# Start of the expert pipeline in the MoE phase: order of transposes, weight splits and products for the first two tiles

A Trainium2 kernel in raw Bass, reviewed for correctness before it was run.

## The reference

~~~python
import math
import jax, jax.numpy as jnp
from jax import lax
import numpy as np
D_MODEL = 1024
BATCH = 1
SEQ = 1024
DEPTH = 2
N_META = 16
N_A_LAYERS = DEPTH // 2
N_B_LAYERS = DEPTH - N_A_LAYERS
SSM_GROUP = 16
SSM_GROUPS = D_MODEL // SSM_GROUP
SSM_STATE = 64
DT_MIN = 1e-3
DT_MAX = 1e-1
HEAD_DIM = 64
N_Q_HEADS = D_MODEL // HEAD_DIM
N_KV_HEADS = 4
GQA_GROUP = N_Q_HEADS // N_KV_HEADS
KV_DIM = N_KV_HEADS * HEAD_DIM
WINDOW = 128
BLOCK = 128
PAD_FRONT = BLOCK - N_META
NEG = -1e30
N_EXPERT_GROUPS = 4
EXPERTS_PER_GROUP = 8
N_EXPERTS = N_EXPERT_GROUPS * EXPERTS_PER_GROUP
TOP_K = 2
D_EXPERT = D_MODEL // 2
MOE_BLOCK = 128
RMS_EPS = 1e-6
kernel_name = 'yoco_s5_swa_sink_hier_moe'
F32 = jnp.float32
def rmsnorm(x, g):
    xf = x.astype(F32)
    y = xf * lax.rsqrt(jnp.mean(xf * xf, axis=-1, keepdims=True) + RMS_EPS)
    return (y * g.astype(F32)).astype(x.dtype)
def s5_mixer(u, a_re, a_im, log_dt, b_re, b_im, c_re, c_im, d_skip, w_glu):
    bsz, L, _ = u.shape
    uf = u.astype(F32)
    ug = uf.reshape(bsz, L, SSM_GROUPS, SSM_GROUP).astype(jnp.complex64)
    lam = lax.complex(a_re.astype(F32), a_im.astype(F32))
    dt = jnp.exp(log_dt.astype(F32))[:, None]
    a_bar = jnp.exp(lam * dt)
    b = lax.complex(b_re.astype(F32), b_im.astype(F32))
    b_bar = ((a_bar - 1.0) / lam)[:, :, None] * b
    bu = jnp.einsum('blgc,gpc->blgp', ug, b_bar)
    a_seq = jnp.broadcast_to(a_bar, bu.shape)
    def combine(e1, e2):
        a1, s1 = e1
        a2, s2 = e2
        return a2 * a1, a2 * s1 + s2
    _, states = lax.associative_scan(combine, (a_seq, bu), axis=1)
    c = lax.complex(c_re.astype(F32), c_im.astype(F32))
    y = jnp.einsum('blgp,gcp->blgc', states, c).real.reshape(bsz, L, D_MODEL)
    z = jax.nn.gelu(y + d_skip.astype(F32) * uf).astype(u.dtype)
    val, gate = jnp.split(z @ w_glu, 2, axis=-1)
    return val * jax.nn.sigmoid(gate)
def to_blocks(t):
    t = jnp.pad(t, ((0, 0), (PAD_FRONT, 0)) + ((0, 0),) * (t.ndim - 2))
    return t.reshape((t.shape[0], t.shape[1] // BLOCK, BLOCK) + t.shape[2:])
def band_keys(tb):
    prev = jnp.pad(tb, ((0, 0), (1, 0), (0, 0), (0, 0), (0, 0)))[:, :-1]
    return jnp.concatenate([prev, tb], axis=2)
def shared_kv(h, w_kv, b_kv):
    bsz, L, _ = h.shape
    k, v = jnp.split(h @ w_kv + b_kv, 2, axis=-1)
    k = k.reshape(bsz, L, N_KV_HEADS, HEAD_DIM)
    v = v.reshape(bsz, L, N_KV_HEADS, HEAD_DIM)
    k_band = band_keys(to_blocks(k))
    v_band = band_keys(to_blocks(v))
    return k_band, v_band, k[:, :N_META], v[:, :N_META]
def swa_sink_attention(h, w_q, b_q, sinks, w_o, b_o, k_band, v_band, k_meta, v_meta):
    bsz, L, _ = h.shape
    q = (h @ w_q + b_q).reshape(bsz, L, N_KV_HEADS, GQA_GROUP, HEAD_DIM)
    qb = to_blocks(q)
    nb = qb.shape[1]
    scale = HEAD_DIM ** -0.5
    s_band = jnp.einsum('bnqkgd,bnskd->bnkgqs', qb, k_band).astype(F32) * scale
    s_meta = jnp.einsum('bnqkgd,bmkd->bnkgqm', qb, k_meta).astype(F32) * scale
    qpos = jnp.arange(nb)[:, None] * BLOCK + jnp.arange(BLOCK)[None, :]
    kpos = jnp.arange(nb)[:, None] * BLOCK - BLOCK + jnp.arange(2 * BLOCK)[None, :]
    diff = qpos[:, :, None] - kpos[:, None, :]
    band_ok = (kpos[:, None, :] >= BLOCK) & (diff >= 0) & (diff < WINDOW)
    mpos = PAD_FRONT + jnp.arange(N_META)
    meta_ok = mpos[None, None, :] <= qpos[:, :, None]
    s_band = jnp.where(band_ok[None, :, None, None], s_band, NEG)
    s_meta = jnp.where(meta_ok[None, :, None, None], s_meta, NEG)
    sink = sinks.astype(F32).reshape(1, 1, N_KV_HEADS, GQA_GROUP, 1, 1)
    sink = jnp.broadcast_to(sink, s_meta.shape[:-1] + (1,))
    probs = jax.nn.softmax(jnp.concatenate([sink, s_meta, s_band], axis=-1), axis=-1)
    p_meta = probs[..., 1:1 + N_META].astype(v_band.dtype)
    p_band = probs[..., 1 + N_META:].astype(v_band.dtype)
    o = (jnp.einsum('bnkgqm,bmkd->bnqkgd', p_meta, v_meta)
         + jnp.einsum('bnkgqs,bnskd->bnqkgd', p_band, v_band))
    o = o.reshape(bsz, nb * BLOCK, D_MODEL)[:, PAD_FRONT:]
    return o @ w_o + b_o
def hier_moe(h, w_grp, b_grp, w_exp, b_exp, w_gate, w_up, w_down):
    bsz, L, D = h.shape
    t = h.reshape(-1, D)
    T = t.shape[0]
    grp_prob = jax.nn.softmax((t @ w_grp + b_grp).astype(F32), axis=-1)
    p_g, g_idx = lax.top_k(grp_prob, 1)
    exp_logits = (t @ w_exp + b_exp).astype(F32).reshape(T, N_EXPERT_GROUPS, EXPERTS_PER_GROUP)
    sel_idx = jnp.broadcast_to(g_idx[:, :, None], (T, 1, EXPERTS_PER_GROUP))
    sel_logits = jnp.take_along_axis(exp_logits, sel_idx, axis=1)[:, 0]
    q_top, e_local = lax.top_k(jax.nn.softmax(sel_logits, axis=-1), TOP_K)
    q_top = q_top / jnp.sum(q_top, axis=-1, keepdims=True)
    gates = p_g * q_top
    experts = g_idx * EXPERTS_PER_GROUP + e_local
    n_assign = T * TOP_K
    flat_e = experts.reshape(-1)
    flat_tok = jnp.repeat(jnp.arange(T), TOP_K)
    flat_gate = gates.reshape(-1)
    order = jnp.argsort(flat_e)
    se = flat_e[order]
    stok = flat_tok[order]
    sgate = flat_gate[order]
    counts = jnp.bincount(flat_e, length=N_EXPERTS)
    padded = (counts + MOE_BLOCK - 1) // MOE_BLOCK * MOE_BLOCK
    pad_end = jnp.cumsum(padded)
    pad_start = pad_end - padded
    start = jnp.cumsum(counts) - counts
    dest = pad_start[se] + jnp.arange(n_assign) - start[se]
    n_rows = (n_assign // MOE_BLOCK + 1 + N_EXPERTS) * MOE_BLOCK
    n_blk = n_rows // MOE_BLOCK
    row_tok = jnp.full((n_rows,), T, dtype=jnp.int32).at[dest].set(stok)
    t_pad = jnp.concatenate([t, jnp.zeros((1, D), t.dtype)], axis=0)
    xb = t_pad[row_tok].reshape(n_blk, MOE_BLOCK, D)
    blk_e = jnp.minimum(jnp.searchsorted(pad_end, jnp.arange(n_blk) * MOE_BLOCK, side='right'),
                        N_EXPERTS - 1)
    def run_block(args):
        xblk, e = args
        hid = jax.nn.silu(xblk @ w_gate[e]) * (xblk @ w_up[e])
        return hid @ w_down[e]
    yb = lax.map(run_block, (xb, blk_e)).reshape(n_rows, D)
    contrib = yb[dest] * sgate[:, None].astype(yb.dtype)
    out = jnp.zeros_like(t).at[stok].add(contrib)
    return out.reshape(bsz, L, D)
def setup_inputs(seed: int = 0) -> dict:
    key = jax.random.key(seed)
    ks = iter(jax.random.split(key, 40))
    nrm = lambda shape, s: jax.random.normal(next(ks), shape, F32) * s
    G, P, C = SSM_GROUPS, SSM_STATE, SSM_GROUP
    a_im0 = jnp.pi * jnp.arange(P, dtype=F32)
    return {
        'x': nrm((BATCH, SEQ, D_MODEL), 1.0),
        'meta_tokens': nrm((N_META, D_MODEL), 1.0),
        'norm_mix': 1.0 + nrm((DEPTH, D_MODEL), 0.02),
        'norm_ffn': 1.0 + nrm((DEPTH, D_MODEL), 0.02),
        'norm_kv': 1.0 + nrm((D_MODEL,), 0.02),
        'norm_final': 1.0 + nrm((D_MODEL,), 0.02),
        'ssm_a_re': -0.5 * jnp.exp(nrm((N_A_LAYERS, G, P), 0.05)),
        'ssm_a_im': a_im0 + nrm((N_A_LAYERS, G, P), 0.01),
        'ssm_log_dt': jax.random.uniform(next(ks), (N_A_LAYERS, G), F32,
                                         minval=math.log(DT_MIN), maxval=math.log(DT_MAX)),
        'ssm_b_re': nrm((N_A_LAYERS, G, P, C), (2 * C) ** -0.5),
        'ssm_b_im': nrm((N_A_LAYERS, G, P, C), (2 * C) ** -0.5),
        'ssm_c_re': nrm((N_A_LAYERS, G, C, P), P ** -0.5),
        'ssm_c_im': nrm((N_A_LAYERS, G, C, P), P ** -0.5),
        'ssm_d': nrm((N_A_LAYERS, D_MODEL), 1.0),
        'ssm_w_glu': nrm((N_A_LAYERS, D_MODEL, 2 * D_MODEL), D_MODEL ** -0.5),
        'w_kv': nrm((D_MODEL, 2 * KV_DIM), D_MODEL ** -0.5),
        'b_kv': nrm((2 * KV_DIM,), 0.01),
        'w_q': nrm((N_B_LAYERS, D_MODEL, D_MODEL), D_MODEL ** -0.5),
        'b_q': nrm((N_B_LAYERS, D_MODEL), 0.01),
        'attn_sinks': nrm((N_B_LAYERS, N_Q_HEADS), 1.0),
        'w_o': nrm((N_B_LAYERS, D_MODEL, D_MODEL), D_MODEL ** -0.5),
        'b_o': nrm((N_B_LAYERS, D_MODEL), 0.01),
        'moe_w_grp': nrm((DEPTH, D_MODEL, N_EXPERT_GROUPS), D_MODEL ** -0.5),
        'moe_b_grp': nrm((DEPTH, N_EXPERT_GROUPS), 0.01),
        'moe_w_exp': nrm((DEPTH, D_MODEL, N_EXPERTS), D_MODEL ** -0.5),
        'moe_b_exp': nrm((DEPTH, N_EXPERTS), 0.01),
        'moe_w_gate': nrm((DEPTH, N_EXPERTS, D_MODEL, D_EXPERT), D_MODEL ** -0.5),
        'moe_w_up': nrm((DEPTH, N_EXPERTS, D_MODEL, D_EXPERT), D_MODEL ** -0.5),
        'moe_w_down': nrm((DEPTH, N_EXPERTS, D_EXPERT, D_MODEL), D_EXPERT ** -0.5),
    }
def reference(x, meta_tokens, norm_mix, norm_ffn, norm_kv, norm_final,
              ssm_a_re, ssm_a_im, ssm_log_dt, ssm_b_re, ssm_b_im, ssm_c_re, ssm_c_im,
              ssm_d, ssm_w_glu, w_kv, b_kv, w_q, b_q, attn_sinks, w_o, b_o,
              moe_w_grp, moe_b_grp, moe_w_exp, moe_b_exp, moe_w_gate, moe_w_up, moe_w_down):
    bsz = x.shape[0]
    meta = jnp.broadcast_to(meta_tokens[None].astype(x.dtype), (bsz, N_META, D_MODEL))
    h = jnp.concatenate([meta, x], axis=1)
    shared = None
    for layer in range(DEPTH):
        if layer < N_A_LAYERS:
            i = layer
            h = h + s5_mixer(rmsnorm(h, norm_mix[layer]), ssm_a_re[i], ssm_a_im[i], ssm_log_dt[i],
                             ssm_b_re[i], ssm_b_im[i], ssm_c_re[i], ssm_c_im[i],
                             ssm_d[i], ssm_w_glu[i])
        else:
            if shared is None:
                shared = shared_kv(rmsnorm(h, norm_kv), w_kv, b_kv)
            j = layer - N_A_LAYERS
            k_band, v_band, k_meta, v_meta = shared
            h = h + swa_sink_attention(rmsnorm(h, norm_mix[layer]), w_q[j], b_q[j], attn_sinks[j],
                                       w_o[j], b_o[j], k_band, v_band, k_meta, v_meta)
        h = h + hier_moe(rmsnorm(h, norm_ffn[layer]), moe_w_grp[layer], moe_b_grp[layer],
                         moe_w_exp[layer], moe_b_exp[layer], moe_w_gate[layer],
                         moe_w_up[layer], moe_w_down[layer])
    h = rmsnorm(h, norm_final)
    return h[:, N_META:]
_drawn_inputs = setup_inputs
def setup_inputs(seed=0):
    import zlib
    import numpy as np
    out = dict(_drawn_inputs(seed))
    spreads = {}
    factors = {'norm_kv': 3.253,
     'norm_final': 7.325,
     'ssm_a_re': 39.04,
     'b_q': 6.917,
     'attn_sinks': 5.462,
     'b_kv': 6.367,
     'b_o': 5.643}
    for name, (base, spread) in spreads.items():
        noise = np.random.default_rng([zlib.crc32(name.encode()), seed]).standard_normal(out[name].shape)
        drawn = base * np.exp(spread * noise) if base else spread * noise
        out[name] = __import__('jax').numpy.asarray(drawn.astype(out[name].dtype))
    for name, factor in factors.items():
        out[name] = (out[name] * factor).astype(out[name].dtype)
    return out
~~~

## The kernel before

This version passed the check below.

Parts that the change does not touch are left out, as marked.

~~~python
import math
from contextlib import ExitStack
import numpy as np
import concourse.bass as bass
from concourse import mybir
F32 = mybir.dt.float32
F32R = mybir.dt.float32r
F16 = mybir.dt.float16
I32 = mybir.dt.int32
U32 = mybir.dt.uint32
ALU = mybir.AluOpType
ACT = mybir.ActivationFunctionType
AX = mybir.AxisListType
D = 1024
SEQ = 1024
N_META = 16
T_ALL = SEQ + N_META
P = 128
DC = D // P
XT = SEQ // P
EPS = 1e-6
G = 64
C = 16
S = 64
J = G // 2
L = 8
NCH = T_ALL // L
BLK = 13
NBLK = NCH // BLK
HW = (2 * L - 1) * C
LOG2E = 1.4426950408889634
LN2_A, LN2_B = 0.693359375, -2.12194440e-4
TWO_PI_A = 6.28125
TWO_PI_B = 2 * math.pi - TWO_PI_A
ROUND = 12582912.0
FACT = [1.0 / math.factorial(n) for n in range(8)]
W_KV = 4
N_YC = 4
RAW_AT = (229344 - 6 * 8192) // 256 * 256
TILE_ORDER = (XT,) + tuple(range(XT))
# ... lines 41 to 49 left out
def semaphore_source(nc, ctx, prefix):
# ... lines 51 to 54 left out
    def sem(name):
        sems.append(nc.alloc_semaphore(name=prefix + name))
# ... lines 57 to 68 left out
def phase_mixer(nc, t):
    NT = XT + 1
    W = BLK - 1
    NH = G // 4
    HB = 4
    NU = J // 2
    NE = J // 4
    JC = J * C
    J8 = J // 4
    CB = DC
    NQ = 4
    QW = D // NQ
    BANKS = 6
    RW = G * NCH
    MR = 2 * N_META
# ... lines 84 to 86 left out
    with ExitStack() as ctx:
        def sb(name, shape, dt=F32):
            return ctx.enter_context(nc.sbuf_tensor("mix_" + name, shape, dt))
# ... lines 90 to 131 left out
        HALF = 4 * RW // 2
# ... lines 133 to 162 left out
        pst = ctx.enter_context(nc.psum_tensor("mix_pst", [P, 2, D], F32))
        psr = ctx.enter_context(nc.psum_tensor("mix_psr", [P, 4, 512], F32))
# ... lines 165 to 402 left out
        def _(dve):
# ... lines 404 to 408 left out
            V = nc.vector
# ... lines 410 to 432 left out
            R = [lam[:, q, :] for q in range(20)]
# ... lines 434 to 519 left out
            for i in range(1, BLK):
                prev = st_a[:, i - 1].rearrange("p e a b -> p (e a) b").unsqueeze(1).to_broadcast([P, 2, 2 * J, NBLK])
                link(V.tensor_tensor(pr1, rot[:, :, :, 0:1].to_broadcast([P, 2, 2 * J, NBLK]), prev, ALU.mult))
                halves = pr1.rearrange("p o a b -> p (o a b)").rearrange("p (x q m) -> p x q m", q=2, m=M1)
                link(V.tensor_tensor(sm1.rearrange("p (x m) -> p x m", m=M1), halves[:, :, 0], halves[:, :, 1], ALU.add))
                place = st_a[:, i].rearrange("p e (o j) b -> p e o (j b)", o=2)
                link(V.tensor_tensor(place, place, sm1.rearrange("p (o e m) -> p e o m", o=2, e=NE), ALU.add))
# ... lines 527 to 529 left out
            for b in range(1, NBLK - 1):
                if b == 5:
                    V.memset(ptiny[:], 0.0).then_inc(carries_begun, 1)
                link(V.tensor_tensor(prc, rot[:, :, :, BLK - 1], carry[:, :, b].unsqueeze(1).to_broadcast([P, 2, 2 * J]),
                                     ALU.mult))
                halves = prc.rearrange("p o a -> p (o a)").rearrange("p (x q j) -> p x q j", q=2, j=4)
                link(V.tensor_tensor(smc.rearrange("p (x j) -> p x j", j=4), halves[:, :, 0], halves[:, :, 1], ALU.add))
                link(V.tensor_tensor(carry.rearrange("p (e o j) b -> p e o j b", o=2, j=4)[:, :, :, :, b + 1],
                                     last_place.rearrange("p e (o j) b -> p e o j b", o=2)[:, :, :, :, b],
# ... lines 539 to 601 left out
        def _(pe):
            T = nc.tensor
# ... lines 604 to 613 left out
            pe.wait_ge(pick_set, 3)
            T.matmul(psr[:, 3, :], pick, g_raw, start=True, stop=True).then_inc(g_mm, 1)
            pe.wait_ge(xn_done, NT)
            for k in range(G // 4):
# ... lines 618 to 623 left out
                if k == 7:
                    pe.wait_ge(c_in, 32)
                    pe.wait_ge(bbar_done, 1)
                    for x in range(2):
                        for a in range(8):
                            for r in range(2):
                                last = T.matmul(psr[rows[r], 2 + x, a * S:(a + 1) * S], c_raw[:, x, a, :],
                                                ident[:].rearrange("p (j r c) -> p r j c", r=2, c=C)[:, r], start=True, stop=True)
                    last.then_inc(c_t, 1)
                    pe.wait_ge(xm2_in, 16 * L)
# ... lines 634 to 640 left out
            for j in range(J + 1):
# ... lines 642 to 649 left out
                if j >= 1:
# ... lines 651 to 654 left out
                    for r in range(2):
                        for q in range(2):
                            last = T.matmul(psr[rows[r], 2 + i % 2, q * NCH:(q + 1) * NCH],
                                            vt[:, i % 2, q * P + r * S:q * P + (r + 1) * S],
                                            uc[:, 2 * i + r, :], start=True, stop=True)
                    last.then_inc(x_mm, 1)
            pe.wait_ge(bbar_done, 1)
            pe.wait_ge(dd_done, 1)
            for u in range(J8):
# ... lines 664 to 667 left out
                for gi in range(4):
                    j = 4 * u + gi
                    for part, (b, ca) in enumerate(((v_re, ca_re), (v_im, ca_ni))):
                        for r in range(2):
                            T.matmul(psr[0:C, (2 * u + r) % 4, gi * P:(gi + 1) * P], b[rows[r], j, 0, :],
                                     ca[rows[r], j, 0:L, :].rearrange("p k c -> p (k c)"),
                                     start=(gi == 0 and part == 0), stop=False)
                for r in range(2):
                    last = T.matmul(psr[0:C, (2 * u + r) % 4, :].rearrange("p (g m) -> p g m", g=4)[:, :, 0:C],
                                    ident[0:C, 0:C], dd[:, h_groups(2 * u + r), :], start=False, stop=True)
                last.then_inc(h_mm, 1)
            def outputs(u):
# ... lines 680 to 682 left out
                for jj in range(2):
                    j = 2 * u + jj
                    out = [psr[:, 2 * (u % 2) + r, jj * NCH:(jj + 1) * NCH] for r in range(2)]
                    for r in range(2):
                        T.matmul(out[r], tm[:, 2 * j + r, 0:P], uc[:, 2 * j + r, :], start=True, stop=False)
                    for part, ca in enumerate((ca_re, ca_ni)):
                        for r in range(2):
                            last = T.matmul(out[r], ca[rows[r], j, 1:, :].rearrange("p k c -> p (k c)"),
                                            st_n[rows[r], 8 * (u // 2) + 4 * part + j % 4, :], start=False, stop=(part == 1))
                last.then_inc(y_mm, 1)
            def to_chunks(v):
# ... lines 694 to 710 left out
            for _ in range(30):
                T.matmul(pst[:, 1, 512:512 + P], ident[:], ident[:], start=True, stop=True)
            pe.wait_ge(tm_in, 32 * L)
            pe.wait_ge(carry_set, 1)
# ... lines 715 to 721 left out
            def products(q, i, c):
                out = acc(q * NT + i)
                zh, zl = z_hi[:, c, i * P:(i + 1) * P], z_lo[:, c, i * P:(i + 1) * P]
                wh, wl = w_hi[q % 2][:, c, :], w_lo[q % 2][:, c, :]
                nc.tensor.matmul(out, zh, wh, start=(c == 0), stop=False)
                nc.tensor.matmul(out, zl, wh, start=False, stop=False)
                return nc.tensor.matmul(out, zh, wl, start=False, stop=(c == DC - 1))
            def meta_products(q):
                out = acc(q * NT + XT)[0:MR, :]
# ... lines 731 to 747 left out
            for q in range(NQ):
# ... lines 749 to 763 left out
                pe.wait_ge(m_lo_done, q + 1)
                T.matmul(acc(q * NT + XT)[0:N_META, :], meta_sum[:, :], m_hi[:, :], start=True, stop=False)
                T.matmul(acc(q * NT + XT)[0:N_META, :], meta_sum[:, :], m_lo[:, :], start=False, stop=True).then_inc(acc_done, 1)
N_GRP = 4
E_GRP = 8
N_EXP = N_GRP * E_GRP
N_LG = N_GRP + N_EXP
F = D // 2
FC = F // P
RT = -(-T_ALL // P)
DH = 64
N_KV = 4
N_HEADS = D // DH
GQA = N_HEADS // N_KV
KV = N_KV * DH
NEG = -1e30
SC_W = N_META + 2 * P
K_META = tuple((3 * m + 1) * P + m * N_META for m in range(3))
K_W = XT * P + len(K_META) * N_META
# ... lines 783 to 789 left out
def projections(nc, t, sb, sem, ident, mhalf, ss, rstd, ps_x, acc):
    NT = XT + 1
    NC = W_KV + DC
# ... lines 793 to 818 left out
    HALVES = ((0, 512), (512, 512))
    REST = (XT * P, N_META)
# ... lines 821 to 851 left out
    def project_pool(pool):
        G_ = nc.gpsimd
# ... lines 854 to 869 left out
    def project_act(act):
        A = nc.scalar
        A.dma_start(bv[:, :], t["b_kv"][KV:].partition_broadcast(P)).then_inc(bias_in, 16)
        A.dma_start(bk[:, :], t["b_kv"][0:KV].rearrange("(c p) -> p c", p=P),
                    allow_slow_non_contiguous=True).then_inc(bias_in, 16)
        A.dma_start(bq[:, :], t["b_q"][0].rearrange("(c p) -> p c", p=P),
                    allow_slow_non_contiguous=True).then_inc(bias_in, 16)
        A.dma_start(g_q[:, :], t["norm_mix"][1].rearrange("(p c) -> p c", c=DC)).then_inc(gain_in, 16)
        def squares(j):
# ... lines 879 to 901 left out
    def project_dve(dve):
        V = nc.vector
# ... lines 904 to 956 left out
    def project_pe(pe):
        T = nc.tensor
# ... lines 959 to 996 left out
def phase_moe(nc, t, layer, out=None):
    NT = XT + 1 if layer == 0 else XT
    last_layer = out is not None
    KC = DC // 2
    FW = FC // 2
    XTR = 2 * T_ALL // P
    TILES = N_EXP + XTR
    NO_ROW = 2047
    PACK = 2048
    ROWS = SEQ + (N_META if layer == 0 else 0)
    XB = 3
    NB = 6
# ... lines 1009 to 1013 left out
    with ExitStack() as ctx:
        def sb(name, shape, dt=F32):
            return ctx.enter_context(nc.sbuf_tensor(f"moe{layer}_{name}", shape, dt))
        def ps(name, banks):
            return ctx.enter_context(nc.psum_tensor(f"moe{layer}_{name}", [P, banks * 512], F32))
# ... lines 1019 to 1109 left out
        EARLY = (5, 6, 7)
# ... lines 1111 to 1119 left out
        def _(sp):
# ... lines 1121 to 1131 left out
            sp.dma_start(b_rt[0:N_GRP, :], t["moe_b_grp"][layer].rearrange("(n o) -> n o", o=1),
                         allow_slow_non_contiguous=True).then_inc(b_rt_in, 16)
            sp.dma_start(b_rt[N_GRP:, :], t["moe_b_exp"][layer].rearrange("(n o) -> n o", o=1),
                         allow_slow_non_contiguous=True).then_inc(b_rt_in, 16)
            for i in range(NT):
                sp.wait_ge(xn_done, i + 1)
# ... lines 1138 to 1144 left out
            n_q = sp.value_load(n_more[0:1, 0:1], min_val=0, max_val=XTR) + N_EXP
            def load_of(k, tile, number):
                expert = sp.value_load(tile_exp[0:1, bass.ds(tile, 1)], min_val=0, max_val=N_EXP - 1)
                for i, kk in enumerate(k):
                    sp.wait_ge(lo_done, number + (i - NB + 1))
                    sp.wait_ge(list_ready, 2)
                    src_e = bass.ds(expert, 1)
# ... lines 1152 to 1155 left out
                    sp.dma_start(raw[:, kk, :].rearrange("p (c f) -> p c f", c=KC if kk < 4 else FW),
                                 src.rearrange("o p c f -> (o p) c f")).then_inc(raw_in[kk], 16)
            with sp.Fori(2, n_q) as e:
                load_of(range(4), e, e * 6)
                load_of(range(4, 6), e - 1, e * 6 + 4)
# ... lines 1161 to 1191 left out
        def _(pool):
            G_ = nc.gpsimd
# ... lines 1194 to 1247 left out
            def gather(index):
                G_.indirect_dma_start(xg[:, :], None, xn_dram[:, :],
                                      bass.IndirectOffsetOnAxis(index.bitcast(U32), 0),
                                      bounds_check=last_x, oob_is_err=False).then_inc(xg_in, 16)
            def scatter(tile, step):
                column(si, idx_out, tile, step)
                G_.indirect_dma_start(y_dram[:, :], bass.IndirectOffsetOnAxis(si[:, :].bitcast(U32), 0),
                                      y[:, :], None,
                                      bounds_check=last_y, oob_is_err=False).then_inc(y_out, 16)
                pool.wait_ge(y_out, tile * 16 + 16)
                G_.tensor_tensor(unit[:, 1:2], mhalf[:, :], mhalf[:, :], ALU.mult).then_inc(y_free, 1)
# ... lines 1259 to 1262 left out
            for tile in range(1, 3):
                pool.wait_ge(xt_mm, tile)
                column(gi, idx_in, tile, tile)
                gather(gi[:, :])
            with pool.Fori(1, n_q - 2) as e:
                pool.wait_ge(xt_mm, e + 2)
                column(gi, idx_in, e + 2, e * 2 + 1)
# ... lines 1270 to 1284 left out
        def _(act):
            A = nc.scalar
# ... lines 1287 to 1294 left out
                if i + 2 < NT:
                    squares(i + 2)
                act.wait_ge(xt_mm_r, i + 1)
                if i >= 2:
                    act.wait_ge(lg_mm, i - 1)
                n = rows(i)
                A.copy(xt_r[:, i % 2, :, 0:n],
                       ps_r[i % 2].rearrange("p (c m) -> p c m", c=DC)[:, :, 0:n]).then_inc(xt_cp_r, 1)
                if i in EARLY:
                    k = EARLY.index(i)
                    act.wait_ge(raw_in[k], 16)
                    A.copy(hi[:, first_pieces(k) % 3, :], raw[:, k, :]).then_inc(hi_done, 3 if k == 0 else 1)
            act.wait_ge(exp_ready, 1)
            A.activation(eg[:, :, :], eg[:, :, :], ACT.Exp).then_inc(exp_done, 1)
            act.wait_ge(exp_ready, 2)
            A.activation(col["e2"][:, :], col["e2"][:, :], ACT.Exp).then_inc(exp_done, 1)
            act.wait_ge(list_ready, 2)
            n_q = act.value_load(n_more[0:1, 0:1], min_val=0, max_val=XTR) + N_EXP
            def split_hi(number, k, loads):
                act.wait_ge(raw_in[k], loads)
                act.wait_ge(w_used, number - 2)
                A.copy(hi[:, slot(number, k), :], raw[:, k, :]).then_inc(hi_done, 1)
            def slot(number, k):
                return number % 3 if isinstance(number, int) else k % 3
            def x_hi_part(e):
                act.wait_ge(xt_mm, e + 1)
                A.copy(x_hi[:, :, :].rearrange("p c m -> p (c m)"), ps_xt[:, :]).then_inc(xt_hi, 1)
            def silu_of(e):
                act.wait_ge(w_used, 4 if isinstance(e, int) and e == 0 else e * 6 + 2)
                A.activation(silu[:, :], ps_g[:, :], ACT.Silu).then_inc(silu_done, 1)
            def hidden_hi_part(e):
                act.wait_ge(ht_mm, e + 1)
                A.copy(h_hi[:, :, :].rearrange("p c m -> p (c m)"), ps_ht[:, :]).then_inc(ht_hi, 1)
            def store_y(e, used):
                act.wait_ge(w_used, used)
                act.wait_ge(y_free, e + 1)
                A.copy(y[:, :], ps_y[:, :]).then_inc(y_done, 1)
            act.wait_ge(x0_mm, 1)
            A.copy(x_hi[:, 0:KC, :].rearrange("p c m -> p (c m)"), ps_xt[:, 0:512]).then_inc(x0_hi, 1)
            act.wait_ge(xt_mm, 1)
            A.copy(x_hi[:, KC:, :].rearrange("p c m -> p (c m)"), ps_xt[:, 512:]).then_inc(xt_hi, 1)
            split_hi(first_pieces(3), 3, 16)
            silu_of(0)
            x_hi_part(1)
            for k in range(3):
                split_hi(6 + k, k, 32)
            hidden_hi_part(0)
            with act.Fori(1, n_q - 1) as e:
                split_hi(e * 6 + 3, 3, e * 16 + 16)
                split_hi(e * 6 + 4, 4, e * 16)
                act.wait_ge(hid_done, e)
                silu_of(e)
                split_hi(e * 6 + 5, 5, e * 16)
                x_hi_part(e + 1)
                for k in range(3):
                    split_hi(e * 6 + 6 + k, k, e * 16 + 32)
                hidden_hi_part(e)
                store_y(e - 1, e * 6 + 6)
            split_hi(n_q * 6 - 3, 3, n_q * 16)
            split_hi(n_q * 6 - 2, 4, n_q * 16 - 16)
            act.wait_ge(hid_done, n_q - 1)
            silu_of(n_q - 1)
            split_hi(n_q * 6 - 1, 5, n_q * 16 - 16)
            for k in range(2):
                act.wait_ge(raw_in[k], n_q * 16 + 16)
                act.wait_ge(w_used, n_q * 6 + k - 2)
                A.copy(hi[:, k, :], raw[:, k, :]).then_inc(hi_done, 1)
            hidden_hi_part(n_q - 1)
            store_y(n_q - 2, n_q * 6)
            if not last_layer:
                for n in range(W_KV):
                    act.wait_ge(gained, n + 1)
                    A.copy(t["w_hi"][:, n], t["w_raw"][:, n]).then_inc(wkv_hi, 1)
            store_y(n_q - 1, n_q * 6 + 2)
            if last_layer:
                for i in range(NT):
                    act.wait_ge(h_new, 2 * (i + 1))
                    if i:
                        act.wait_ge(fin_sq, i)
                    A.activation(xg[:, :], h[:, i, :], ACT.Square, accum_out=ss[:, i:i + 1]).then_inc(fin_sq, 1)
            else:
                project_act(act)
        @block.vector
        def _(dve):
            V = nc.vector
            n_dve = [0]
            def link(ins):
                ins.then_inc(dve_step, 1)
# ... lines 1383 to 1491 left out
            dve.wait_ge(slot_mm, 1)
            table = ps_g[:, 0:TILES]
            link(V.tensor_scalar(row[:, :], table, -1.0, float(NO_ROW), ALU.mult, ALU.add))
            V.scalar_tensor_tensor(idx_in[:, :], table, float(NO_ROW), row[:, :], ALU.add, ALU.min).then_inc(rows_ready, 1)
            V.tensor_scalar(second[:, :], table, 0.0, None, ALU.is_lt)
            link(V.scalar_tensor_tensor(row[:, :], table, float(NO_ROW), row[:, :], ALU.add, ALU.min))
            link(V.scalar_tensor_tensor(idx_out[:, :], row[:, :], 2.0, second[:, :], ALU.mult, ALU.add))
            link(V.tensor_tensor(after[0:1, :, :], incl[0:1, :].unsqueeze(1).to_broadcast([1, XTR, N_EXP]),
                                 iota_t[0:1, 0:XTR].unsqueeze(2).to_broadcast([1, XTR, N_EXP]), ALU.is_le))
            link(V.reduce_sum(second[0:1, 0:XTR], after[0:1, :, :], AX.X))
            V.tensor_copy(tile_exp[0:1, N_EXP:TILES], second[0:1, 0:XTR]).then_inc(list_ready, 1)
            V.tensor_copy(n_more[0:1, :], incl[0:1, N_EXP - 1:N_EXP]).then_inc(list_ready, 1)
            link(V.tensor_scalar(col["tmpc"][:, :], col["e2"][:, :], 1.0, None, ALU.add))
            link(V.reciprocal(col["tmpc"][:, :], col["tmpc"][:, :]))
            link(V.tensor_tensor(gates[:, 0, :], col["pg"][:, :], col["tmpc"][:, :], ALU.mult))
            link(V.tensor_tensor(gates[:, 1, :], gates[:, 0, :], col["e2"][:, :], ALU.mult))
            dve.wait_ge(list_ready, 2)
            n_q = dve.value_load(n_more[0:1, 0:1], min_val=0, max_val=XTR) + N_EXP
            def split_lo(number, k, slot):
                dve.wait_ge(hi_done, number + 1)
                V.tensor_tensor(lo[:, slot, :], raw[:, k, :], hi[:, slot, :].bitcast(F32),
                                ALU.subtract).then_inc(lo_done, 1)
            def x_lo_part(e):
                dve.wait_ge(xt_hi, e + 1)
                V.tensor_tensor(x_lo[:, :, :].rearrange("p c m -> p (c m)"), ps_xt[:, :],
                                x_hi[:, :, :].bitcast(F32).rearrange("p c m -> p (c m)"),
                                ALU.subtract).then_inc(xt_lo, 1)
            def hidden(e):
                dve.wait_ge(silu_done, e + 1)
                dve.wait_ge(w_used, 6 if isinstance(e, int) and e == 0 else e * 6 + 4)
                V.tensor_tensor(hid[:, :], ps_u[:, :], silu[:, :], ALU.mult).then_inc(hid_done, 1)
            def hidden_lo_part(e):
                dve.wait_ge(ht_hi, e + 1)
                V.tensor_tensor(h_lo[:, :, :].rearrange("p c m -> p (c m)"), ps_ht[:, :],
                                h_hi[:, :, :].bitcast(F32).rearrange("p c m -> p (c m)"),
                                ALU.subtract).then_inc(ht_lo, 1)
            for q, (ready, done) in enumerate(((x0_hi, x0_lo), (xt_hi, xt_lo))):
                dve.wait_ge(ready, 1)
                part = slice(KC * q, KC * (q + 1))
                V.tensor_tensor(x_lo[:, part, :].rearrange("p c m -> p (c m)"), ps_xt[:, 512 * q:512 * (q + 1)],
                                x_hi[:, part, :].bitcast(F32).rearrange("p c m -> p (c m)"),
                                ALU.subtract).then_inc(done, 1)
            split_lo(first_pieces(3), 3, first_pieces(3) % 3)
            x_lo_part(1)
            hidden(0)
            for k in range(3):
                split_lo(6 + k, k, k)
            hidden_lo_part(0)
            with dve.Fori(1, n_q - 1) as e:
                for k in (3, 4, 5):
                    split_lo(e * 6 + k, k, k % 3)
                x_lo_part(e + 1)
                dve.wait_ge(ht_mm, e)
                hidden(e)
                for k in range(3):
                    split_lo(e * 6 + 6 + k, k, k)
                hidden_lo_part(e)
            for k in (3, 4, 5):
                split_lo(n_q * 6 - 6 + k, k, k % 3)
            dve.wait_ge(ht_mm, n_q - 1)
            hidden(n_q - 1)
            for k in range(2):
                split_lo(n_q * 6 + k, k, k)
            hidden_lo_part(n_q - 1)
            if not last_layer:
                dve.wait_ge(wkv_in, 16 * (W_KV + 1))
                for n in range(W_KV):
                    V.tensor_tensor(t["w_raw"][:, n], t["w_raw"][:, n], g_kv[:, :].unsqueeze(2).to_broadcast([P, DC, P]),
                                    ALU.mult).then_inc(gained, 1)
                for n in range(W_KV):
                    dve.wait_ge(wkv_hi, n + 1)
                    V.tensor_tensor(t["w_lo"][:, n], t["w_raw"][:, n], t["w_hi"][:, n].bitcast(F32),
                                    ALU.subtract).then_inc(wkv_lo, 1)
                project_dve(dve)
            def final_scale(i):
                if i == 0:
                    dve.wait_ge(gain_in, 16)
                dve.wait_ge(fin_rstd, i + 1)
                V.scalar_tensor_tensor(h[:, i, :], h[:, i, :], rstd[:, i:i + 1], gain[:, :], ALU.mult,
                                       ALU.mult).then_inc(fin_done, 1)
            for i in range(NT if last_layer else 0):
                n = rows(i)
                dve.wait_ge(yc_in[i % NB], 16 * (i // NB + 1))
                for k in range(2):
                    V.scalar_tensor_tensor(h[0:n, i, :], yc[0:n, i % NB, k, :], gates[0:n, k, i:i + 1],
                                           h[0:n, i, :], ALU.mult, ALU.add).then_inc(h_new, 1)
                    dve.wait_ge(h_new, 2 * i + k + 1)
                if last_layer and i >= 2:
                    final_scale(i - 2)
# ... lines 1581 to 1584 left out
        def _(pe):
            T = nc.tensor
            def spare_products(n):
                for _ in range(n):
                    T.matmul(ps_u[:, 0:P], ident[:], ident[:], start=True, stop=True)
            pe.wait_ge(ident_step, 2)
            spare_products(8)
# ... lines 1592 to 1618 left out
                    turn_logits(i - 2)
            tile_logits(NT - 1)
            turn_logits(NT - 2)
            turn_logits(NT - 1)
            pe.wait_ge(consts_set, 3)
            pe.wait_ge(zero_set, 1)
            for k in range(2):
                pe.wait_ge(mask_ready, k + 1)
                for i0, i1, n in ((0, XT, P),) + (((XT, NT, N_META),) if NT > XT else ()):
                    m = msk[0:n, k, i0 * N_EXP:i1 * N_EXP]
                    first, final = k == 0 and i0 == 0, k == 1 and i1 == NT
                    T.matmul(ps_m[:, i0 * N_EXP:i1 * N_EXP], tri[0:n, :], m, start=first, stop=final)
                    last = T.matmul(by_tile[:, i0 + 1:i1 + 1, :], ones[0:n, :],
                                    m.rearrange("p (i e) -> p i e", e=N_EXP), start=first, stop=final)
            last.then_inc(pfx_mm, 1)
            pe.wait_ge(tiles_done, 1)
            for b, ms in enumerate(slot_parts):
                pe.wait_ge(oh_done, b + 1)
                for m in ms:
                    last = T.matmul(ps_g[:, 0:TILES], oh_slot[:, m, :], oh_tile[:, m, :],
                                    start=(m == 0), stop=(m == 2 * NT - 1))
            last.then_inc(slot_mm, 1)
            spare_products(18)
            pe.wait_ge(list_ready, 2)
            n_q = pe.value_load(n_more[0:1, 0:1], min_val=0, max_val=XTR) + N_EXP
            def transpose_x(e, halves=False):
                pe.wait_ge(xg_in, e * 16 + 16)
                for c in range(DC):
                    last = T.transpose(ps_xt[:, c * P:(c + 1) * P],
                                       xg[:, :].rearrange("p (m c) -> p c m", c=DC)[:, c, :], ident[:])
                    if halves and c == KC - 1:
                        last.then_inc(x0_mm, 1)
                last.then_inc(xt_mm, 1)
            def transpose_hidden(e):
                pe.wait_ge(hid_done, e + 1)
                for c in range(FC):
                    last = T.transpose(ps_ht[:, c * P:(c + 1) * P],
                                       hid[:, :].rearrange("p (m c) -> p c m", c=FC)[:, c, :], ident[:])
                last.then_inc(ht_mm, 1)
            def products(out, x_h, x_l, w_h, w_l, first, final):
                T.matmul(out, x_h, w_h, start=first, stop=False)
                T.matmul(out, x_l, w_h, start=False, stop=False)
                return T.matmul(out, x_h, w_l, start=False, stop=final)
            def gate_up(e, number, slots, halves=False):
                if not halves:
                    pe.wait_ge(xt_lo, e + 1)
                for k in range(4):
                    if halves and k < 2:
                        pe.wait_ge((x0_lo, xt_lo)[k], 1)
                    pe.wait_ge(lo_done, number(k) + 1)
                    dst = ps_g if k < 2 else ps_u
                    for c in range(KC):
                        cc = KC * (k % 2) + c
                        last = products(dst[:, :], x_hi[:, cc, :], x_lo[:, cc, :],
                                        hi[:, slots[k], c * F:(c + 1) * F], lo[:, slots[k], c * F:(c + 1) * F],
                                        cc == 0, cc == DC - 1)
                    last.then_inc(w_used, 3 if isinstance(number(k), int) and number(k) == 2 else 1)
            def down(e, number, slots=(1, 2)):
                pe.wait_ge(ht_lo, e + 1)
                for k in range(2):
                    pe.wait_ge(lo_done, number(k) + 1)
                    s = slots[k]
                    for c in range(FW):
                        cc = FW * k + c
                        for half in range(2):
                            w = slice(c * D + 512 * half, c * D + 512 * half + 512)
                            last = products(ps_y[:, 512 * half:512 * half + 512], h_hi[:, cc, :], h_lo[:, cc, :],
                                            hi[:, s, w], lo[:, s, w], cc == 0, cc == FC - 1)
                    last.then_inc(w_used, 1)
            transpose_x(0, halves=True)
            gate_up(0, lambda k: 2 + k, [(2 + k) % 3 for k in range(4)], halves=True)
            transpose_x(1)
            transpose_hidden(0)
            with pe.Fori(1, n_q - 1) as e:
                gate_up(e, lambda k: e * 6 + k, [k % 3 for k in range(4)])
                transpose_x(e + 1)
                down(e - 1, lambda k: e * 6 + 4 + k)
                transpose_hidden(e)
            gate_up(n_q - 1, lambda k: n_q * 6 - 6 + k, [k % 3 for k in range(4)])
            down(n_q - 2, lambda k: n_q * 6 - 2 + k)
            transpose_hidden(n_q - 1)
            pe.wait_ge(y_done, n_q - 1)
            down(n_q - 1, lambda k: n_q * 6 + k, slots=(0, 1))
            if not last_layer:
                pe.wait_ge(wkv_lo, W_KV)
                project_pe(pe)
def phase_attend(nc, t):
    H2 = 2
    HALF = D // 2
    SPLITS = {0: (0,), 1: (1,), 2: (2,), 3: (3,), 4: (4,), 5: (5,), 6: (6,), 7: (7,), 8: (8, 9), 9: (10,), 10: (11,),
              11: (12,), 12: (13,), 13: (14,), 14: (15,)}
    HEAD = 1 + P + N_META
    SECOND = HEAD + N_META
    ROW = SECOND + HEAD + P
    NS = XT * DC
    h, q_t, k_t, v_sb = t["h"], t["q_t"], t["k_t"], t["v_sb"]
    with ExitStack() as ctx:
        def sb(name, shape, dt=F32):
            return ctx.enter_context(nc.sbuf_tensor("att_" + name, shape, dt))
        def ps(name, shape):
            return ctx.enter_context(nc.psum_tensor("att_" + name, shape, F32))
        sem = semaphore_source(nc, ctx, "att_")
        ident = sb("ident", [P, P])
        own_only = sb("own_only", [P, P])
        is_own = sb("is_own", [P, P])
        own_t = sb("own_t", [P, P])
        sinks = sb("sinks", [P, N_HEADS])
        raw = sb("raw", [P, 4, HALF])
        lead(nc, sb, 0)
        wo_at = aligned(nc.sbuf_base)
        wo_hi, wo_lo = (sb(f"wo_{x}", [P, DC, D], F32R) for x in ("hi", "lo"))
        sm = sb("sm", [P, 2, ROW])
        nm = sb("nm", [P, 2, H2])
        pr = sb("pr", [P, 2, ROW])
        rs = sb("rs", [P, 2, H2])
        rinv = sb("rinv", [P, 2, H2])
        pt = sb("pt", [P, 2, 3 * P])
# ... lines 1736 to 1784 left out
        def _(pool):
            nc.gpsimd.memset(v_meta[:], 0.0).then_inc(v_meta_zeros, 1)
            make_identity(nc, pool, ident, ident_step)
            G_ = nc.gpsimd
# ... lines 1789 to 1803 left out
        def _(act):
            A = nc.scalar
# ... lines 1806 to 1845 left out
        def _(dve):
            V = nc.vector
            def scores(s):
# ... lines 1849 to 1864 left out
                V.reduce_max(nm[:, s % 2, :], sm[:, s % 2, 0:2 * SECOND].rearrange("p (r m) -> p r m", r=H2)[:, :, 0:HEAD], AX.X,
                             negate=True).then_inc(nm_done, 1)
            def normalize(s):
                dve.wait_ge(exp_done, 2 * (s + 1))
# ... lines 1869 to 1921 left out
        def _(pe):
            T = nc.tensor
            def scores(s):
# ... lines 1925 to 1927 left out
                outs = [ps_s[:, 2 * (s % 2) + r, :] for r in range(H2)]
                halves = [slice(r * DH, (r + 1) * DH) for r in range(H2)]
                lo, w = key_run(i)[0], width(s)
                for out, rows in zip(outs, halves):
                    last = T.matmul(out[:, 0:w], q_t[rows, c, i * P:(i + 1) * P], k_t[rows, c // 2, lo:lo + w],
                                    start=True, stop=True)
                last.then_inc(sc_mm, 1)
            def transpose_weights(s):
# ... lines 1936 to 1943 left out
            def outputs(s):
# ... lines 1945 to 1951 left out
                outs = [ps_o[r * DH:(r + 1) * DH, 0:P] for r in range(H2)]
                T.matmul(ps_o[:, 0:P], v_meta[:, c // 2, :], pt[0:3 * N_META, s % 2, 2 * P:], start=True, stop=False)
                for r in range(H2):
                    last = T.matmul(outs[r], v_sb[:, max(i - 1, 0), vc], pt[:, s % 2, r * P:(r + 1) * P], start=False, stop=(i == 0))
                if i:
                    pe.wait_ge(own_set, s - DC + 1)
                    pe.wait_ge(v_step_set, i)
                    for r in range(H2):
                        last = T.matmul(outs[r], v_step[:, i % 2, vc], p_own[:, s % 2, r * P:(r + 1) * P], start=False, stop=True)
                last.then_inc(pv_mm, 1)
            def project(i, half, cs):
# ... lines 1963 to 1968 left out
                for c in cs:
                    oh, ol = o_hi[:, i % 2, c, :], o_lo[:, i % 2, c, :]
                    wh, wl = (w[:, c, 512 * half:512 * half + 512] for w in (wo_hi, wo_lo))
                    T.matmul(y, oh, wh, start=(c == 0), stop=False)
                    T.matmul(y, ol, wh, start=False, stop=False)
                    last = T.matmul(y, oh, wl, start=False, stop=(c == DC - 1))
                if cs[-1] == DC - 1:
                    last.then_inc(y_mm, 1)
            def spare_products(n):
                for _ in range(n):
                    T.matmul(ps_y[:, 0:P], ident[:], ident[:], start=True, stop=True)
            scores(0)
            scores(1)
# ... lines 1982 to 1999 left out
def program(nc, arrays):
    t = {name: nc.dram_tensor(name, a.shape, F32, kind="ExternalInput").ap() for name, a in arrays.items()}
    out = nc.dram_tensor("out", (1, SEQ, D), F32, kind="ExternalOutput").ap()
    for name, shape in (("xm_dram", [N_META, D]), ("h_dram", [C, G, HW]), ("zm_dram", [2 * G * C * L]),
                        ("xn_dram0", [T_ALL, D]), ("y_dram0", [2 * T_ALL, D]),
                        ("xn_dram1", [SEQ, D]), ("y_dram1", [2 * SEQ, D])):
        t[name] = nc.dram_tensor(name, shape, F32).ap()
    with ExitStack() as ctx:
        t["h_at"] = -(-nc.sbuf_base // 32) * 32
        t["h"] = ctx.enter_context(nc.sbuf_tensor("h", [P, XT + 1, D], F32))
        t["gain"] = ctx.enter_context(nc.sbuf_tensor("gain", [P, D], F32))
        phase_mixer(nc, t)
        t["gates"] = ctx.enter_context(nc.sbuf_tensor("gates", [P, 2, XT + 1], F32))
        lead(nc, lambda *a: ctx.enter_context(nc.sbuf_tensor(*a, F32)), 0)
# ... lines 2014 to 2022 left out
        with ExitStack() as att:
            att.enter_context(nc.sbuf_tensor("qkv", [P, (t["qkv_end"] - t["qkv_at"]) // 4], F32))
            phase_attend(nc, t)
        phase_moe(nc, t, 1, out)
def kernel(**inputs):
    from concourse import bacc
    from concourse.bass_utils import run_bass_kernel_spmd
    arrays = {name: np.ascontiguousarray(a) for name, a in inputs.items()}
    nc = bacc.Bacc("TRN2", target_bir_lowering=False, num_devices=1)
    program(nc, arrays)
    results = run_bass_kernel_spmd(nc, [arrays], core_ids=[0])
    return results.results[0]["out"]
~~~

## The change

The change tightens the start of the expert pipeline so that the tensor engine idles less between tile 0 and tile 1. The transposes of tile 1's rows move into tile 0's gate/up products, and tile 0's hidden transposes move behind the first weight piece of tile 1. To feed that order, ACT and DVE split weight piece 6 before they split the tile 1 activations. The loop's first trip on the tensor engine is peeled, so its loop now starts at 2.

~~~diff
--- before.py
+++ after.py
@@ -1334,10 +1334,11 @@
             act.wait_ge(xt_mm, 1)
             A.copy(x_hi[:, KC:, :].rearrange("p c m -> p (c m)"), ps_xt[:, 512:]).then_inc(xt_hi, 1)
             split_hi(first_pieces(3), 3, 16)
             silu_of(0)
+            split_hi(6, 0, 32)
             x_hi_part(1)
-            for k in range(3):
+            for k in range(1, 3):
                 split_hi(6 + k, k, 32)
             hidden_hi_part(0)
             with act.Fori(1, n_q - 1) as e:
                 split_hi(e * 6 + 3, 3, e * 16 + 16)
@@ -1531,11 +1532,12 @@
                 V.tensor_tensor(x_lo[:, part, :].rearrange("p c m -> p (c m)"), ps_xt[:, 512 * q:512 * (q + 1)],
                                 x_hi[:, part, :].bitcast(F32).rearrange("p c m -> p (c m)"),
                                 ALU.subtract).then_inc(done, 1)
             split_lo(first_pieces(3), 3, first_pieces(3) % 3)
+            split_lo(6, 0, 0)
             x_lo_part(1)
             hidden(0)
-            for k in range(3):
+            for k in range(1, 3):
                 split_lo(6 + k, k, k)
             hidden_lo_part(0)
             with dve.Fori(1, n_q - 1) as e:
                 for k in (3, 4, 5):
@@ -1658,12 +1660,14 @@
             def products(out, x_h, x_l, w_h, w_l, first, final):
                 T.matmul(out, x_h, w_h, start=first, stop=False)
                 T.matmul(out, x_l, w_h, start=False, stop=False)
                 return T.matmul(out, x_h, w_l, start=False, stop=final)
-            def gate_up(e, number, slots, halves=False):
+            def gate_up(e, number, slots, halves=False, between={}):
                 if not halves:
                     pe.wait_ge(xt_lo, e + 1)
                 for k in range(4):
+                    if k in between:
+                        between[k]()
                     if halves and k < 2:
                         pe.wait_ge((x0_lo, xt_lo)[k], 1)
                     pe.wait_ge(lo_done, number(k) + 1)
                     dst = ps_g if k < 2 else ps_u
@@ -1685,12 +1689,14 @@
                             last = products(ps_y[:, 512 * half:512 * half + 512], h_hi[:, cc, :], h_lo[:, cc, :],
                                             hi[:, s, w], lo[:, s, w], cc == 0, cc == FC - 1)
                     last.then_inc(w_used, 1)
             transpose_x(0, halves=True)
-            gate_up(0, lambda k: 2 + k, [(2 + k) % 3 for k in range(4)], halves=True)
-            transpose_x(1)
-            transpose_hidden(0)
-            with pe.Fori(1, n_q - 1) as e:
+            gate_up(0, lambda k: 2 + k, [(2 + k) % 3 for k in range(4)], halves=True, between={3: lambda: transpose_x(1)})
+            gate_up(1, lambda k: 6 + k, [k % 3 for k in range(4)], between={1: lambda: transpose_hidden(0)})
+            transpose_x(2)
+            down(0, lambda k: 10 + k)
+            transpose_hidden(1)
+            with pe.Fori(2, n_q - 1) as e:
                 gate_up(e, lambda k: e * 6 + k, [k % 3 for k in range(4)])
                 transpose_x(e + 1)
                 down(e - 1, lambda k: e * 6 + 4 + k)
                 transpose_hidden(e)
~~~

## The check

The check is the build for the chip, then a run in the instruction-level simulator with its race detector on. The run must end, and the outputs must be finite and agree with the reference within bounds. The ways it can end:

A. it passes
B. a data race: two accesses to the same memory (SBUF, PSUM or DRAM) that nothing orders, a PSUM bank conflict among them
C. a semaphore race: a wait that different increments can meet, or an increment or clear that is not ordered with a wait and can change what the wait sees
D. deadlock or hang: instructions wait on each other for ever, whether the build finds the cycle, the simulator stops, or the run times out
E. NaN or inf turns up in an output or on the way
F. wrong values: finite, but they differ from the reference by more than the check allows
G. a read of memory that was never written or still holds another tile's data, or an access out of bounds
H. the build refuses the kernel: no space, an operand or instruction that the hardware rules do not allow, or a check of the builder such as low-precision accumulation
I. the chip stops the program with an error

## The review, before the run

**Piece numbers and `w_used`.** Tile 0's gate/up uses pieces 2 to 5. Piece 2 adds 3 and the others add 1, so `w_used` reads 3, 4, 5, 6 after k = 0, 1, 2, 3. Tile 1 uses pieces 6 to 9, and `down(0)` uses 10 and 11.

**hi/lo weight ring, three slots.** `split_hi(6, 0, 32)` waits for `w_used` ≥ 4. That is piece 3, the previous owner of slot 0. Piece 7 waits for 5 and piece 8 for 6. `split_lo(6, 0, 0)` follows `hi_done` ≥ 7. Safe.

**ps_xt.** `transpose_x(1)` now runs before k = 3 of `gate_up(0)`. By then PE has passed `(x0_lo, xt_lo)[k]` for k = 0 and 1, so both halves of tile 0 have been read out. `transpose_x(2)` follows `xt_lo` ≥ 2. Safe.

**xg.** Pool gathers tile 1 after `xt_mm` ≥ 1 and tile 2 after `xt_mm` ≥ 2. PE waits for 32 and then 48 on `xg_in`. Safe.

**ps_g, ps_u, ps_ht, hid.**
- `silu_of(0)` precedes `split_hi(6)` on ACT, and `gate_up(1)` waits for `lo_done` ≥ 7, so ps_g is free.
- `transpose_hidden(0)` waits for `hid_done` ≥ 1 before k = 2 rewrites ps_u.
- The transposes inside open accumulation groups go to other PSUM tensors.
- `transpose_hidden(1)` follows the `ht_lo` wait in `down(0)`.

**Deadlock.** ACT runs split 5, silu 0, split 6, x_hi 1, splits 7 and 8, h_hi 0. DVE follows with lo 5, lo 6, x_lo 1, hidden 0, lo 7, lo 8, h_lo 0. PE needs `lo_done` ≥ 6 for k = 3, then `xt_lo` ≥ 2 and `lo_done` ≥ 7. No cycle appears. The peeled trip matches the old e = 1 body, and `Fori(2, n_q - 1)` continues at e = 2. Each semaphore here keeps one incrementing engine.

**x_hi and x_lo: the place that deserves the least trust.** Each is one buffer. `products` reads `x_hi[:, cc, :]` and `x_lo[:, cc, :]` with no tile parity, and `x_hi_part` overwrites the whole of `x_hi`.

ACT's only guard in `x_hi_part` is `act.wait_ge(xt_mm, e + 1)`. That used to be enough: `transpose_x(1)` came after all of `gate_up(0)`, so `xt_mm` = 2 also meant that the last reader of tile 0's activations had finished. The loop still relies on this.

With `between={3: lambda: transpose_x(1)}`, `xt_mm` reaches 2 before k = 3. PE then issues k = 3, which reads chunks `cc = KC * (k % 2) + c`, that is 4 to 7 of `x_hi` and `x_lo`, in twelve matmuls. Nothing orders these reads before ACT's `A.copy(x_hi[...], ps_xt[:, :])` for tile 1.

Other possible sources of the order:
- The new `split_hi(6, 0, 32)` stands just before `x_hi_part(1)`, but its wait is `w_used` ≥ 4, which covers only k = 1. k = 3 needs `w_used` ≥ 6.
- `silu_of(0)` also waits only for 4.
- `raw_in[0]` ≥ 32 comes from a load. The visible load code gates on `lo_done`, which does not cover the k = 3 reads.
- The first ACT wait for 6 is in `split_hi(8, ...)`, after the copy.

DVE has the same gap. `x_lo_part(1)` needs only `xt_hi` ≥ 2. The wait for `w_used` ≥ 6 is in `hidden(0)`, one step later. The write of `x_lo` is therefore unordered with k = 3 as well.

If the load of piece 6 arrives late, the copy may happen to run after k = 3 and the values may be right. That is luck of timing, and a detector that follows semaphore order still reports it. If the load is early, ps_u for tile 0 mixes two tiles. Moving the transposes earlier needs a `w_used` ≥ 6 wait before both activation writes, or a second activation buffer.

**Numerics, shapes, dtypes.** Unchanged.

Chances: A 5%, B 88%, C 1%, D 2%, E 0.5%, F 2.5%, G 0.5%, H 0.4%, I 0.1%.

Forecast: B.

## The result

The version failed with a data race.

~~~text
RaceCondition: Single-core race (core 0)
WRITE(moe0_x_hi) without proper synchronization with prior op READ(moe0_x_hi) which is PE instruction #2016, but this WRITE is only synchronized with PE instructions through #2013.
Prior Instruction I-5259 :  PE Matmult out=[dt.float32@moe0_ps_u_set:[[512, 128], [1, 512]]] in=[dt.float32r@moe0_lo_set+4096:[[6144, 128], [1, 512]], dt.float32r@moe0_x_hi_set+512:[[1024, 128], [1, 128]]] start_tensor_calc=False stop_tensor_calc=False tile_size=(128, 128) tile_position=(0, 0) 
Current Instruction I-4240 : ACT TensorCopy wait:S[moe0_xt_mm]>=2 out=[dt.float32r@moe0_x_hi_set:[[1024, 128], [1, 1024]]] in=[dt.float32@moe0_ps_xt_set:[[1024, 128], [1, 1024]]]  update:S[moe0_xt_hi]++1
~~~

## The repair

A later version passed the same check. Against the failing version:

~~~diff
--- before.py
+++ after.py
@@ -1323,28 +1323,31 @@
                 act.wait_ge(w_used, 4 if isinstance(e, int) and e == 0 else e * 6 + 2)
                 A.activation(silu[:, :], ps_g[:, :], ACT.Silu).then_inc(silu_done, 1)
             def hidden_hi_part(e):
                 act.wait_ge(ht_mm, e + 1)
                 A.copy(h_hi[:, :, :].rearrange("p c m -> p (c m)"), ps_ht[:, :]).then_inc(ht_hi, 1)
             def store_y(e, used):
                 act.wait_ge(w_used, used)
                 act.wait_ge(y_free, e + 1)
                 A.copy(y[:, :], ps_y[:, :]).then_inc(y_done, 1)
-            act.wait_ge(x0_mm, 1)
-            A.copy(x_hi[:, 0:KC, :].rearrange("p c m -> p (c m)"), ps_xt[:, 0:512]).then_inc(x0_hi, 1)
-            act.wait_ge(xt_mm, 1)
-            A.copy(x_hi[:, KC:, :].rearrange("p c m -> p (c m)"), ps_xt[:, 512:]).then_inc(xt_hi, 1)
+            def x_hi_halves(e):
+                act.wait_ge(x0_mm, e + 1)
+                A.copy(x_hi[:, 0:KC, :].rearrange("p c m -> p (c m)"), ps_xt[:, 0:512]).then_inc(x0_hi, 1)
+                act.wait_ge(xt_mm, e + 1)
+                A.copy(x_hi[:, KC:, :].rearrange("p c m -> p (c m)"), ps_xt[:, 512:]).then_inc(xt_hi, 1)
+            x_hi_halves(0)
             split_hi(first_pieces(3), 3, 16)
             silu_of(0)
-            split_hi(6, 0, 32)
-            x_hi_part(1)
-            for k in range(1, 3):
+            for k in range(2):
                 split_hi(6 + k, k, 32)
+            act.wait_ge(w_used, 6)
+            x_hi_halves(1)
+            split_hi(8, 2, 32)
             hidden_hi_part(0)
             with act.Fori(1, n_q - 1) as e:
                 split_hi(e * 6 + 3, 3, e * 16 + 16)
                 split_hi(e * 6 + 4, 4, e * 16)
                 act.wait_ge(hid_done, e)
                 silu_of(e)
                 split_hi(e * 6 + 5, 5, e * 16)
                 x_hi_part(e + 1)
                 for k in range(3):
@@ -1520,28 +1523,30 @@
             def hidden(e):
                 dve.wait_ge(silu_done, e + 1)
                 dve.wait_ge(w_used, 6 if isinstance(e, int) and e == 0 else e * 6 + 4)
                 V.tensor_tensor(hid[:, :], ps_u[:, :], silu[:, :], ALU.mult).then_inc(hid_done, 1)
             def hidden_lo_part(e):
                 dve.wait_ge(ht_hi, e + 1)
                 V.tensor_tensor(h_lo[:, :, :].rearrange("p c m -> p (c m)"), ps_ht[:, :],
                                 h_hi[:, :, :].bitcast(F32).rearrange("p c m -> p (c m)"),
                                 ALU.subtract).then_inc(ht_lo, 1)
-            for q, (ready, done) in enumerate(((x0_hi, x0_lo), (xt_hi, xt_lo))):
-                dve.wait_ge(ready, 1)
-                part = slice(KC * q, KC * (q + 1))
-                V.tensor_tensor(x_lo[:, part, :].rearrange("p c m -> p (c m)"), ps_xt[:, 512 * q:512 * (q + 1)],
-                                x_hi[:, part, :].bitcast(F32).rearrange("p c m -> p (c m)"),
-                                ALU.subtract).then_inc(done, 1)
+            def x_lo_halves(e):
+                for q, (ready, done) in enumerate(((x0_hi, x0_lo), (xt_hi, xt_lo))):
+                    dve.wait_ge(ready, e + 1)
+                    part = slice(KC * q, KC * (q + 1))
+                    V.tensor_tensor(x_lo[:, part, :].rearrange("p c m -> p (c m)"), ps_xt[:, 512 * q:512 * (q + 1)],
+                                    x_hi[:, part, :].bitcast(F32).rearrange("p c m -> p (c m)"),
+                                    ALU.subtract).then_inc(done, 1)
+            x_lo_halves(0)
             split_lo(first_pieces(3), 3, first_pieces(3) % 3)
             split_lo(6, 0, 0)
-            x_lo_part(1)
             hidden(0)
+            x_lo_halves(1)
             for k in range(1, 3):
                 split_lo(6 + k, k, k)
             hidden_lo_part(0)
             with dve.Fori(1, n_q - 1) as e:
                 for k in (3, 4, 5):
                     split_lo(e * 6 + k, k, k % 3)
                 x_lo_part(e + 1)
                 dve.wait_ge(ht_mm, e)
                 hidden(e)
@@ -1655,26 +1660,27 @@
                 pe.wait_ge(hid_done, e + 1)
                 for c in range(FC):
                     last = T.transpose(ps_ht[:, c * P:(c + 1) * P],
                                        hid[:, :].rearrange("p (m c) -> p c m", c=FC)[:, c, :], ident[:])
                 last.then_inc(ht_mm, 1)
             def products(out, x_h, x_l, w_h, w_l, first, final):
                 T.matmul(out, x_h, w_h, start=first, stop=False)
                 T.matmul(out, x_l, w_h, start=False, stop=False)
                 return T.matmul(out, x_h, w_l, start=False, stop=final)
-            def gate_up(e, number, slots, halves=False, between={}):
+            def gate_up(e, number, slots, halves=False, turn_before=None):
                 if not halves:
                     pe.wait_ge(xt_lo, e + 1)
                 for k in range(4):
-                    if k in between:
-                        between[k]()
+                    if k == turn_before:
+                        pe.wait_ge(xt_lo, e + 1)
+                        transpose_x(e + 1, halves=True)
                     if halves and k < 2:
-                        pe.wait_ge((x0_lo, xt_lo)[k], 1)
+                        pe.wait_ge((x0_lo, xt_lo)[k], e + 1)
                     pe.wait_ge(lo_done, number(k) + 1)
                     dst = ps_g if k < 2 else ps_u
                     for c in range(KC):
                         cc = KC * (k % 2) + c
                         last = products(dst[:, :], x_hi[:, cc, :], x_lo[:, cc, :],
                                         hi[:, slots[k], c * F:(c + 1) * F], lo[:, slots[k], c * F:(c + 1) * F],
                                         cc == 0, cc == DC - 1)
                     last.then_inc(w_used, 3 if isinstance(number(k), int) and number(k) == 2 else 1)
             def down(e, number, slots=(1, 2)):
@@ -1684,20 +1690,21 @@
                     s = slots[k]
                     for c in range(FW):
                         cc = FW * k + c
                         for half in range(2):
                             w = slice(c * D + 512 * half, c * D + 512 * half + 512)
                             last = products(ps_y[:, 512 * half:512 * half + 512], h_hi[:, cc, :], h_lo[:, cc, :],
                                             hi[:, s, w], lo[:, s, w], cc == 0, cc == FC - 1)
                     last.then_inc(w_used, 1)
             transpose_x(0, halves=True)
-            gate_up(0, lambda k: 2 + k, [(2 + k) % 3 for k in range(4)], halves=True, between={3: lambda: transpose_x(1)})
-            gate_up(1, lambda k: 6 + k, [k % 3 for k in range(4)], between={1: lambda: transpose_hidden(0)})
+            gate_up(0, lambda k: 2 + k, [(2 + k) % 3 for k in range(4)], halves=True, turn_before=3)
+            transpose_hidden(0)
+            gate_up(1, lambda k: 6 + k, [k % 3 for k in range(4)], halves=True)
             transpose_x(2)
             down(0, lambda k: 10 + k)
             transpose_hidden(1)
             with pe.Fori(2, n_q - 1) as e:
                 gate_up(e, lambda k: e * 6 + k, [k % 3 for k in range(4)])
                 transpose_x(e + 1)
                 down(e - 1, lambda k: e * 6 + 4 + k)
                 transpose_hidden(e)
             gate_up(n_q - 1, lambda k: n_q * 6 - 6 + k, [k % 3 for k in range(4)])
~~~

## Which parts matter

Each of these was run through the same check:

- only the part of the repair at lines 1332 to 1342 (from `act.wait_ge(x0_mm, 1)`) of the failing version: deadlocked ("DeadlockException: Deadlock detected! / simulate(): machine quiescent with 8 timeline(s) still parked — deadlock: /   core 0 I-3729: parked on SemWait { wait: SyncWait { sync_type: semaphore, id: 162, ant_name: Some("moe0_lo_done"), wait_mode: sem_ge_reg, wait_value: None, wait_reg: Some("SP_tmp_3726") }, receive_overhead_ns: 0 }")
- only the part of the repair at lines 1529 to 1539 (from `for q, (ready, done) in enumerate(((x0_hi, x0_lo), (xt_hi, xt_lo))):`) of the failing version: failed with a data race, as before
- the repair without its part at lines 1332 to 1342 (from `act.wait_ge(x0_mm, 1)`) of the failing version: failed with a data race, as before
- the repair without its part at lines 1529 to 1539 (from `for q, (ready, done) in enumerate(((x0_hi, x0_lo), (xt_hi, xt_lo))):`) of the failing version: deadlocked ("DeadlockException: Deadlock detected! / simulate(): machine quiescent with 7 timeline(s) still parked — deadlock: /   core 0 I-3743: parked on SemWait { wait: SyncWait { sync_type: semaphore, id: 162, ant_name: Some("moe0_lo_done"), wait_mode: sem_ge_reg, wait_value: None, wait_reg: Some("SP_tmp_3740") }, receive_overhead_ns: 0 }")

## Why

**The fault.** `x_hi` and `x_lo` are single buffers. Tile 0's `gate_up` reads them through its last step, k = 3, where `cc = KC * (k % 2) + c` selects chunks 4 to 7. Before the change, `transpose_x(1)` came after all of `gate_up(0)`. So `xt_mm` = 2 meant two things: tile 1's rows were in `ps_xt`, and PE had finished with tile 0's activations. `x_hi_part` relied on the second meaning, because its only guard is `act.wait_ge(xt_mm, e + 1)`.

The change runs `transpose_x(1)` from `between={3: lambda: transpose_x(1)}`, ahead of k = 3. `xt_mm` now reaches 2 with twelve matmuls of k = 3 still to come. ACT's highest `w_used` wait on the way is 4, in `silu_of(0)` and in `split_hi(6, 0, 32)`; its `raw_in[0]` ≥ 32 wait counts a load. The end of k = 3 is `w_used` = 6 (3, 4, 5, 6 over the four steps).

**The message fits.** The write is an ACT copy of all 1024 columns of `moe0_x_hi` with `wait:S[moe0_xt_mm]>=2`, which is `x_hi_part(1)`. The read goes to `moe0_ps_u`, with `lo` at 4096 and `x_hi` at 512. Counted in elements, that is slot 2 and chunk 4. Only tile 0's k = 3 pairs slot (2+3)%3 = 2 with chunk 4. It is the third product of c = 0. If waits are not numbered, #2014 to #2016 are those three products and #2013 is the last transpose. That numbering is inferred.

**What removes it.** In the ACT part, `act.wait_ge(w_used, 6)` ahead of `x_hi_halves(1)` puts both copies after k = 3. This is a cure, since it orders the real reads before the write. `x_lo` follows, because DVE writes it only after ACT's `xt_hi` or `x0_hi` increment.

**What the part runs decide.**
- Without the ACT part, the race stays. The PE and DVE parts therefore do not cure it. The new `pe.wait_ge(xt_lo, e + 1)` asks for 1, which PE already awaited at k = 1.
- The DVE part alone also leaves the race.
- The ACT part alone deadlocks. In PE order, `transpose_x(1)` runs without `halves`, so `x0_mm` stays at 1. In ACT order, `x_hi_halves(1)` comes after the wait for 6 and waits for `x0_mm` ≥ 2, which nothing supplies. ACT stops before the write, so this run says nothing about the race.
- Without the DVE part, the run also deadlocks. In DVE order, the start-up loop raises `x0_lo` once, and later `x_lo_part(1)` raises only `xt_lo`. PE, at k = 0 of `gate_up(1, ..., halves=True)`, waits for `x0_lo` ≥ 2 for ever. By the visible code, tile 1's `x_hi` and `x_lo` writes both come before that point, and no race was reported. This supports the view that ACT's wait covers `x_lo` too.

In both deadlocks the printed SP wait on `lo_done` is downstream. SP needs splits that stop once ACT or PE stops.

**Unrelated to the race.** The half-tile hand-over for tile 1 (`x_hi_halves`, `x_lo_halves`, `halves=True`), the move of `transpose_hidden(0)`, and the new place of split 7 on ACT are scheduling. The hand-over's three parts must come together because their counts must match. `hidden(0)` ahead of `x_lo_halves(1)` gives a second `w_used` ≥ 6 wait, but it is not needed for order.

**Not settled.** A smaller candidate is `act.wait_ge(w_used, 6)` before `x_hi_part(1)` in the failing version. By the code it adds no cycle, because what PE needs to finish k = 3 (`lo_done` ≥ 6, and `xg_in` ≥ 32 for the transposes) does not come after that wait on ACT. Not run. No run shows whether the values would have come out wrong, or whether the `x_lo` overwrite would have been reported by itself.

## On a chip

Very probably harmful: the Trainium skill's architecture page says engines run in parallel, synchronise only through semaphores, and that unsynchronised access to the same memory is a real hazard. ACT could replace `x_hi` while PE still reads chunks 4 to 7, leaving tile 0's `ps_u` mixed from two tiles. How often depends on timing, and no chip run is shown.

## The review in hindsight

The review chose B and named the buffer, the writer, the reader and the missing wait. The deciding step was to ask what `xt_mm` = 2 had implied before the change: that "the last reader of tile 0's activations had finished", and then to see that k = 3 now comes after that increment. It closed the escape routes with numbers: `w_used` ≥ 4 in `split_hi(6, 0, 32)` and `silu_of(0)`, against the 6 that k = 3 produces.

The proposed cure, "a `w_used` ≥ 6 wait before both activation writes", could be read as one wait on ACT and another on DVE. One wait on ACT before `x_hi_part(1)` should be enough, since `x_lo_part` waits for `xt_hi`. The repair without its DVE part went past the `x_lo` write, by the visible code, with no race reported.

## What to carry to other kernels

When an instruction that increments a semaphore is moved earlier on its engine, list every wait on that semaphore and ask what else the wait proved by program order. Here `xt_mm` meant both "new rows ready" and "old activations no longer read", and the move kept only the first. Either keep the increment after the last reader of the old data, or make the engine that overwrites wait, directly or through another engine's increment, on a count that covers that reader, or use a second buffer, and check that a new wait closes no cycle. When a hand-over is split into halves, change the producer, the middle stage and the consumer together: two of the partial repairs deadlocked.
